# A change to a kernel

A Trainium2 kernel in Tile. Each change is traced through the code before it is run; then its result is given, and at the end why.

## The inputs

From the reference program:

~~~python
D_MODEL = 1024
BATCH = 1
SEQ = 512
DEPTH = 2
GRID_W = 64
CTX_LEN = 256
EPS = 1e-6
F32 = jnp.float32
W_SSM = 256
SSM_GROUP = 16
SSM_GROUPS = W_SSM // SSM_GROUP
SSM_STATE = 64
W_LRU = 256
LRU_BLOCKS = 8
LRU_BLOCK = W_LRU // LRU_BLOCKS
LRU_CONV = 4
LRU_PAD = (2, 1)
LRU_C = 8.0
DA_HEADS = 4
DA_HEAD = 32
DA_VDIM = 2 * DA_HEAD
W_DA = DA_HEADS * DA_VDIM
ROPE_BASE = 10000.0
Q_BLOCK = 128
LAMBDA_INIT_BASE = 0.8
LAMBDA_INIT_AMP = 0.6
LAMBDA_INIT_RATE = 0.3
GLA_HEADS = 4
GLA_DK = 32
GLA_DV = 64
W_GLA = GLA_HEADS * GLA_DV
GLA_RANK = 16
GLA_TAU = 16.0
GLA_CHUNK = 64
N_BRANCH = 4
W_BRANCH = 256
D_FF = 2816
FFN_CONV = 3
FFN_PAD = (1, 1)
IN_TOTAL = sum(s for _, s in IN_LAYOUT)
ALL_PIECES = tuple(n for n, _ in IN_LAYOUT)
CTX_STATE_PIECES = ('ssm_u', 'lru_x', 'da_k', 'da_v', 'gla_k', 'gla_v', 'gla_a')
kernel_name = 'hybrid_gated_s5_rglru_diffattn_gla_dit'
~~~

The reference program's inputs, by name, type and shape:

~~~text
x: float32 [1, 512, 1024]
c: float32 [1, 1024]
ctx: float32 [1, 256, 1024]
c_ctx: float32 [1024]
w_ada: float32 [2, 1024, 6144]
b_ada: float32 [2, 6144]
norm1_g: float32 [2, 1024]
norm2_g: float32 [2, 1024]
w_in: float32 [2, 1024, 6432]
ssm_lam_re: float32 [2, 2, 16, 64]
ssm_lam_im: float32 [2, 2, 16, 64]
ssm_log_step: float32 [2, 2, 16]
ssm_b_re: float32 [2, 2, 16, 64, 16]
ssm_b_im: float32 [2, 2, 16, 64, 16]
ssm_c_re: float32 [2, 2, 16, 16, 64]
ssm_c_im: float32 [2, 2, 16, 16, 64]
ssm_d: float32 [2, 256]
ssm_w_glu: float32 [2, 256, 256]
lru_conv_w: float32 [2, 4, 256]
lru_conv_b: float32 [2, 256]
lru_wr: float32 [2, 2, 8, 32, 32]
lru_br: float32 [2, 2, 256]
lru_wi: float32 [2, 2, 8, 32, 32]
lru_bi: float32 [2, 2, 256]
lru_lam: float32 [2, 2, 256]
da_q_norm: float32 [2, 32]
da_k_norm: float32 [2, 32]
da_lam: float32 [2, 4, 32]
da_out_norm: float32 [2, 64]
gla_wa2: float32 [2, 2, 16, 128]
gla_ba: float32 [2, 2, 128]
gla_out_norm: float32 [2, 64]
w_branch: float32 [2, 4, 256, 1024]
w_out: float32 [2, 1024, 1024]
w_up: float32 [2, 1024, 5632]
ffn_conv_w: float32 [2, 3, 2816]
ffn_conv_b: float32 [2, 2816]
w_down: float32 [2, 2816, 1024]
~~~

## The kernel

This version passes the check below. Parts that the changes do not touch are left out, as marked.

~~~python
import math
from contextlib import ExitStack, nullcontext
import concourse.bass as bass
import concourse.tile as tile
from concourse import mybir
from concourse._compat import with_exitstack
F32 = mybir.dt.float32
F32R = mybir.dt.float32r
I32 = mybir.dt.int32
AF = mybir.ActivationFunctionType
ALU = mybir.AluOpType
AX = mybir.AxisListType
PSUM = bass.MemoryType.PSUM
DRAM = bass.MemoryType.DRAM
P = 128
D = 1024
KT = 8
NLAT = 512
NCTX = 256
T = NLAT + NCTX
DEPTH = 2
DFF = 2816
FT = DFF // P
EPS = 1e-6
LRU_C = 8.0
DA_HEAD = 32
GLA_DK = 32
NCH = T // 8
LN2_HI = 0.693145751953125
LN2_LO = 1.42860676533018e-06
TWO_PI = (6.28125, 0.0019350051879882812, 3.019916e-07)
MAGIC = 12582912.0
MIXER_FIRST = 1000000
PREP_LAST = 2000
DA_AHEAD = 2
EARLY = 6
VEC = (('b_ada', 48), ('norm1', 8), ('norm2', 8), ('ffn_w', 66), ('ffn_b', 22),
       ('lru_cw', 8), ('lru_cb', 2), ('lru_br', 4), ('lru_bi', 4), ('lru_lam', 4),
       ('q_g', 1), ('k_g', 1), ('da_out', 1), ('gla_ba', 2), ('gla_out', 1), ('da_lam', 4),
       ('lam_re', 16), ('lam_im', 16), ('log_step', 16))
VOFF = {}
NV = 0
for _n, _s in VEC:
    VOFF[_n] = (NV, _s)
    NV += _s
ORDER = ('x', 'cT', 'w_ada', 'w_in', 'w_v', 'w_ga', 'w_branch', 'w_out', 'w_up', 'w_down', 'vec',
         's5_b', 's5_c', 's5_d', 'w_glu', 'lru_w', 'gla_wa2', 'consts', 'masks', 'rope', 'cmask')
CONST = (('ident', 128), ('ones', 1), ('bo32', 128), ('bo64', 128), ('eye16', 16), ('sel', 2), ('hm', 4))
COFF = {}
NC = 0
for _n, _s in CONST:
    COFF[_n] = (NC, _s)
    NC += _s
def f32(ap):
    return ap.bitcast(F32)
@with_exitstack
def backbone(ctx, tc, xT, cT, w_ada, w_in, w_v, w_ga, w_branch, w_out, w_up, w_down, vec,
             s5_b, s5_c, s5_d, w_glu, lru_w, gla_wa2, consts, masks, rope, cmask, out, dbg=None):
    nc = tc.nc
    dbg = dbg or {}
    cpool = ctx.enter_context(tc.tile_pool(name="const", bufs=1))
    hp = ctx.enter_context(tc.tile_pool(name="hp", bufs=1))
    wp = ctx.enter_context(tc.tile_pool(name="wp", bufs=3))
    gp_ = ctx.enter_context(tc.tile_pool(name="gp", bufs=25))
    sp = ctx.enter_context(tc.tile_pool(name="sp", bufs=3))
    dp = ctx.enter_context(tc.tile_pool(name="dp", bufs=1, space=DRAM))
    psum = ctx.enter_context(tc.tile_pool(name="psum", bufs=1, space=PSUM))
    def X(name):
        return gp_.tile([P, T], F32, tag="xa", name=name, bufs=8)
    def Y(name, dt=F32):
        return gp_.tile([P, T], dt, tag="y", name=name, bufs=4)
    def Z(name, shape=None, dt=F32):
        return gp_.tile(shape or [P, T], dt, tag="z", name=name, bufs=8)
    def G(name, shape=None, dt=F32):
        return gp_.tile(shape or [P, T], dt, tag="m", name=name, bufs=8)
    def H(name, shape=None, dt=F32):
        return gp_.tile(shape or [P, 512], dt, tag="h", name=name, bufs=6)
    def Q(name, shape=None, dt=F32):
        return gp_.tile(shape or [P, 256], dt, tag="q", name=name, bufs=5)
    def S(name, n, dt=F32, bufs=2):
        return sp.tile([P, n], dt, tag=name, name=name, bufs=bufs)
    def PF(name):
        return psum.tile([P, 512], F32, tag="f", name=name, bufs=3)
    def PS(name):
        return psum.tile([P, 512], F32, tag="s", name=name, bufs=2)
    def P3(name):
        return psum.tile([P, 3, 512], F32, tag="w", name=name, bufs=1)
    def dump(name, ap):
        if name in dbg:
            n = ap.shape[1] if name[1:2] in "hx" or name[0] in "h" else ap.shape[1]
            if "1_" in name and name[0] != "h":
                n = NLAT
            nc.sync.dma_start(dbg[name][:, :n], ap[:, :n])
    c_raw = cpool.tile([P, KT, 2], F32, name="c_raw")
    nc.sync.dma_start(c_raw, cT)
    vt = [cpool.tile([P, NV], F32, name=f"vec{l}") for l in range(DEPTH)]
    for l in range(DEPTH):
        nc.sync.dma_start(vt[l], vec[l])
    cst = cpool.tile([P, NC], F32, name="cst")
    nc.sync.dma_start(cst, consts)
    def C(n):
        o, s = COFF[n]
        return cst[:, o:o + s]
    msk = cpool.tile([P, 2, P], I32, name="msk")
    ident = C('ident')
    epsc = cpool.tile([P, 1], F32, name="epsc")
    nc.vector.memset(epsc, EPS)
    tiny = cpool.tile([P, 1], F32, name="tiny")
    nc.vector.memset(tiny, 1e-30)
    def V(l, name):
        o, n = VOFF[name]
        return vt[l][:, o:o + n]
    cs = cpool.tile([P, KT, 32], F32, name="cs")
    nc.vector.memset(cs, 0.0)
    csig = cpool.tile([P, KT, 2], F32, name="csig")
# ... lines 116 to 118 left out
    for l in range(DEPTH):
        t = cpool.tile([P, 3, 4], F32, name=f"lru_s{l}")
        nc.scalar.activation(t[:, 0, :], V(l, 'lru_lam'), AF.Abs)
        lru_s.append([t[:, i, :] for i in range(3)])
    for l in range(DEPTH):
        nc.scalar.activation(lru_s[l][0], lru_s[l][0], AF.Exp, scale=-1.0)
    for l in range(DEPTH):
        nc.scalar.activation(lru_s[l][0], lru_s[l][0], AF.Ln, bias=1.0)
    for l in range(DEPTH):
        hsc, hbr, hbi = lru_s[l]
        nc.vector.tensor_scalar_min(hbr, V(l, 'lru_lam'), 0.0)
# ... lines 130 to 133 left out
    LAT = (0, NLAT)
    CTX = (NLAT, T)
    last = [None]
    def load_raw(src, nk=KT, cols=P, tag="wraw"):
        t = wp.tile([P, nk, cols], F32, tag=tag, name="wraw", bufs=3)
        last[0] = nc.sync.dma_start(t, src).ins
        return t
    def after():
        return tc.issue_after(last[0])
    def load_split(src, nk=KT, cols=P):
        raw = load_raw(src, nk, cols)
        hi = wp.tile([P, nk, cols], F32R, tag="whi", name="whi", bufs=3)
        lo = wp.tile([P, nk, cols], F32R, tag="wlo", name="wlo", bufs=3)
        nc.scalar.copy(hi, raw)
        nc.vector.tensor_sub(lo, raw, f32(hi))
        return hi, lo
    def split(u, hi, lo, lo_t, hi_t, scale=None, eng=None):
        if scale is None:
            nc.scalar.copy(hi[:, lo_t:hi_t], u[:, lo_t:hi_t])
            nc.vector.tensor_sub(lo[:, lo_t:hi_t], u[:, lo_t:hi_t], f32(hi[:, lo_t:hi_t]))
        else:
            nc.scalar.activation(hi[:, lo_t:hi_t], u[:, lo_t:hi_t], AF.Copy, scale=scale)
            nc.vector.scalar_tensor_tensor(lo[:, lo_t:hi_t], u[:, lo_t:hi_t], scale, f32(hi[:, lo_t:hi_t]),
                                           op0=ALU.mult, op1=ALU.subtract)
    def proj(name, w, act, sg, use, c0=0, cut=None):
        whi, wlo = w
        n = len(act)
        for (a, b) in sg:
            ps = PF(name)
            step = cut or b - a
            for c in range(a, b, step):
                d = c + step
                for k in range(n):
                    hi, lo = act[k]
                    for (wt, x_, st, sp_) in ((whi, hi, k == 0, False), (whi, lo, False, False),
                                              (wlo, hi, False, k == n - 1)):
                        nc.tensor.matmul(ps[:, c - a:d - a], wt[:, k, c0:c0 + P], x_[:, c:d], start=st, stop=sp_)
            use(ps[:, 0:b - a], a, b)
    def proj_all(name, loads, act, parts, use, tail=2):
        n = len(loads)
        ws = {}
        for m in range(n - tail):
            w = load_split(*loads[m])
            proj(name, w, act, parts, lambda ps, a, b: use(m, ps, a, b))
        ws = [load_split(*loads[m]) for m in range(n - tail, n)]
        for pt in parts:
            for i, m in enumerate(range(n - tail, n)):
                proj(name, ws[i], act, [pt], lambda ps, a, b: use(m, ps, a, b))
    def proj_tok(l, which, h, name):
        vt_ = [Z(f"{name}{i}", [P, 3, 256]) for i in range(2)]
        w2 = [load_split(w_v[l, which][:, 4 * i:4 * i + 4, :], nk=4, cols=256) for i in range(2)]
        for tt in range(T // P):
            ps = PF("ps_v" + name)
            for k in range(KT):
                hi, lo = h[k]
                whi, wlo = w2[k // 4]
                for (a, wt, st, sp_) in ((hi, whi, k == 0, False), (lo, whi, False, False), (hi, wlo, False, k == KT - 1)):
                    nc.tensor.matmul(ps[:, 0:256], a[:, tt * P:(tt + 1) * P], wt[:, k % 4, :], start=st, stop=sp_)
            nc.scalar.copy(vt_[tt // 3][:, tt % 3, :], ps[:, 0:256])
        return vt_
    def mmf(name, terms, sg, use):
        for (a, b) in sg:
            ps = PS(name)
            for i, (lhsT, rhs) in enumerate(terms):
                nc.tensor.matmul(ps[:, 0:b - a], lhsT, rhs[:, a:b], start=i == 0, stop=i == len(terms) - 1)
            use(ps[:, 0:b - a], a, b)
    mods = [cpool.tile([P, 48, 2], F32, name=f"mod{l}") for l in range(DEPTH)]
    def ada(l, pairs, first=False):
        mod = mods[l]
        def close(pr, ps, sb, prev):
            if ps is None:
                ps = PF("ps_ac")
            for j in range(2):
                with tc.issue_after(prev) if prev is not None else nullcontext():
                    nc.tensor.matmul(ps[:, 2 * P + 2 * j:2 * P + 2 * j + 2], sb[:, j * P:(j + 1) * P], C('sel'),
                                     start=True, stop=True)
            b0 = pr // KT * 2 * KT + pr % KT
            b = slice(b0, b0 + KT + 1, KT)
            nc.vector.tensor_tensor(mod[:, b, :], ps[:, 2 * P:2 * P + 4].rearrange("p (a b) -> p a b", b=2),
                                    V(l, 'b_ada')[:, b].unsqueeze(2).broadcast_to([P, 2, 2]), op=ALU.add)
        pend = None
        for i, pr in enumerate(pairs):
            ps = PF("ps_ada")
            for j in range(2):
                raw = load_raw(w_ada[l, pr, j], nk=4, cols=2 * P, tag=("wraw", "whi", "wlo")[(2 * i + j) % 3] if first else "wraw")
                for g in range(4):
                    mi = nc.tensor.matmul(ps[32 * g:32 * g + 32, 0:2 * P], cs[:, 4 * j + g, :], raw[:, g, :],
                                          start=j == 0, stop=j == 1, tile_position=(0, 32 * g))
                if j == 0 and first:
                    yield mi.ins
            if first:
                sb = gp_.tile([P, 2 * P], F32, tag="gate", name="adas", bufs=2)
            else:
                sb = S("adas", 2 * P)
            nc.scalar.copy(sb, ps[:, 0:2 * P])
            if first:
                if pend is not None:
                    close(*pend, mi.ins)
                pend = (pr, ps, sb)
                yield mi.ins
            else:
                yield
                close(pr, ps, sb, None)
                yield
        if pend is not None:
            close(*pend, None)
    FIRST = range(KT)
    REST = range(KT, 3 * KT)
    def norm_mod(l, x, g, sh, sc, parts, marks=(None, None)):
        mod = mods[l]
        A = S("modA", 16)
        A3 = A.rearrange("p (k i) -> p k i", i=2)
        for k in range(KT):
            nc.vector.tensor_scalar(A3[:, k, :], mod[:, sc * KT + k, :], 1.0, g[:, k:k + 1], ALU.add, ALU.mult)
        res = []
        for k in range(KT):
            hi = hp.tile([P, T], F32R, tag=f"hh{k}", name="hi")
            lo = hp.tile([P, T], F32R, tag=f"hl{k}", name="lo")
            res.append((hi, lo))
        pn = P3("ps_n")
        acc = None
        for k in range(KT):
            sq = G("sq")
            for (a, b) in parts:
                nc.scalar.activation(sq[:, a:b], x[k][:, a:b], AF.Square)
                if acc is not None:
                    nc.vector.tensor_add(sq[:, a:b], acc[:, a:b], sq[:, a:b])
            acc = sq
            if k == KT - 1:
                warm = S("n_warm", 1)
                nc.scalar.activation(warm, sq[:, 0:1], AF.Sqrt)
        ms, rs, nw = S("n_ms", 6), S("n_rs", 6), S("n_nw", 6)
        pr = {}
        for i, (a, b) in enumerate(parts):
            t0, t1 = a // P, b // P
            pt = pn[:, 0, :] if i == 0 else PS("ps_n")
            for t in range(t0, t1):
                with tc.issue_after(marks[0]) if marks[0] is not None else nullcontext():
                    nc.tensor.matmul(pt[:, t:t + 1], acc[:, t * P:(t + 1) * P], C('ones'), start=True, stop=True)
            mv, rv, nv = ms[:, t0:t1], rs[:, t0:t1], nw[:, t0:t1]
            nc.vector.tensor_scalar(mv, pt[:, t0:t1], 1.0 / D, EPS, ALU.mult, ALU.add)
            nc.scalar.activation(rv, mv, AF.Sqrt)
            nc.vector.reciprocal(rv, rv)
            nc.vector.tensor_mul(nv, rv, rv)
            nc.vector.tensor_mul(nv, nv, mv)
            nc.vector.tensor_scalar(nv, nv, -0.5, 1.5, ALU.mult, ALU.add)
            nc.vector.tensor_mul(rv, rv, nv)
            pb = PS("ps_n") if i else None
            for t in range(t0, t1):
                pr[t] = (pb if i else pn[:, 1 + t // 4, :], (t - t0) % 4 * P)
                with tc.issue_after(marks[1]) if marks[1] is not None else nullcontext():
                    nc.tensor.matmul(pr[t][0][:, pr[t][1]:pr[t][1] + P], rs[:, t:t + 1].broadcast_to([P, P]), ident,
                                     start=True, stop=True)
        for (a, b) in parts:
            cuts = [(max(a, c), min(b, d), i) for i, (c, d) in enumerate((LAT, CTX)) if max(a, c) < min(b, d)]
            for k in range(KT):
                hi, lo = res[k]
                full = G("full")
                for (c, d, i) in cuts:
                    pb, o = pr[c // P]
                    nc.vector.tensor_mul(full[:, c:d], x[k][:, c:d], pb[:, o:o + d - c])
                    nc.scalar.activation(full[:, c:d], full[:, c:d], AF.Identity, scale=A3[:, k, i:i + 1],
                                         bias=mod[:, sh * KT + k, i:i + 1])
                nc.scalar.copy(hi[:, a:b], full[:, a:b])
                nc.vector.tensor_sub(lo[:, a:b], full[:, a:b], f32(hi[:, a:b]))
        return res
    def group_rstd(src, bo, n, sg, name):
        a, b = sg[0][0], sg[-1][1]
        sq = G(name + "sq")
        nc.scalar.activation(sq[:, a:b], src[:, a:b], AF.Square)
        r = G(name + "rs")
        def use(ps, a, b):
            nc.scalar.activation(r[:, a:b], ps, AF.Ln, bias=epsc, scale=1.0 / n)
        mmf(name + "ss", [(bo, sq)], sg, use)
        nc.scalar.activation(r[:, a:b], r[:, a:b], AF.Exp, scale=-0.5)
        return r
# ... lines 310 to 324 left out
    def cmul(o_re, o_im, a_re, a_im, b_re, b_im, t1, t2, neg_im=False):
        tt = nc.vector.tensor_tensor
        tt(t1, a_re, b_re, op=ALU.mult)
        tt(t2, a_im, b_im, op=ALU.mult)
        tt(o_re, t1, t2, op=ALU.subtract)
        tt(t1, a_re, b_im, op=ALU.mult)
        tt(t2, a_im, b_re, op=ALU.mult)
        tt(o_im, t1, t2, op=ALU.add)
    s5w = []
    for l in range(DEPTH):
        s5w.append(dict(
            win=dp.tile([2, 2, P, 8 * P], F32, name=f"s5win{l}"),
            wout=dp.tile([2, 2, P, 8 * P], F32, name=f"s5wout{l}"),
            k=dp.tile([2, P, 240], F32, name=f"s5k{l}"),
            ph=dp.tile([2, 2, P, 8 * NCH], F32, name=f"s5ph{l}"),
            r8=cpool.tile([P, 16], F32, name=f"s5r8{l}")))
    def first():
        return tc.high_priority(offset=MIXER_FIRST)
    def s5_prep(l):
        W = s5w[l]
# ... lines 345 to 367 left out
        pw = sp.tile([P, 2, 9, 16], F32, tag="p_pw", name="p_pw", bufs=1)
# ... lines 369 to 383 left out
        px = sp.tile([P, 2, 2, 16], F32, tag="p_px", name="p_px", bufs=1)
# ... lines 385 to 406 left out
        for d in range(2):
# ... lines 408 to 413 left out
            L = 1
            cur = 0
            while L < NCH:
# ... lines 417 to 422 left out
                if L < NCH:
                    o = 1 - cur
                    s8 = slice(d * 8, d * 8 + 8)
                    cmul(px[:, o, 0, s8], px[:, o, 1, s8], px[:, cur, 0, s8], px[:, cur, 1, s8],
                         px[:, cur, 0, s8], px[:, cur, 1, s8], t1[:, s8], t2[:, s8])
# ... lines 428 to 431 left out
        for hf in range(2):
            kps = []
            for d in range(2):
# ... lines 435 to 455 left out
                def pwb(ri, n, rev):
                    t = pw[:, ri, 0:n, o:o + 4]
                    t = t.rearrange("p k g -> p g k")
                    if rev:
                        t = t[:, :, ::-1]
                    return t
                for g in range(4):
# ... lines 463 to 468 left out
                    v.tensor_tensor(cli[:, g], cr, pi, op=ALU.mult)
                    v.tensor_tensor(u2[:, g], ci, pr, op=ALU.mult)
                    if g % 2:
                        yield
# ... lines 473 to 482 left out
                for g in range(4):
                    for ri, cl in ((0, clr), (1, cli)):
                      with first():
                        nc.tensor.matmul(kp[32 * g:32 * g + 32, 0:P], bd[:, ri, g, :],
                                         cl[:, g, k0:k0 + 8, :].rearrange("p k c -> p (k c)"),
# ... lines 488 to 495 left out
                for ri, bl, sgn in ((0, blr, ALU.subtract), (1, bli, ALU.add)):
                    for g in range(4):
                        pr = pwb(0, 8, d == 0)[:, g].unsqueeze(2).broadcast_to([P, 8, 16])
                        pi = pwb(1, 8, d == 0)[:, g].unsqueeze(2).broadcast_to([P, 8, 16])
                        b0 = bb[:, 0, g].unsqueeze(1).broadcast_to([P, 8, 16])
                        b1 = bb[:, 1, g].unsqueeze(1).broadcast_to([P, 8, 16])
                        v.tensor_tensor(bl[:, g], b0, pr if ri == 0 else pi, op=ALU.mult)
                        v.tensor_tensor(u1[:, g], b1, pi if ri == 0 else pr, op=ALU.mult)
                    v.tensor_tensor(bl, bl, u1, op=sgn)
                    yield
                    pt = P3("ps_bt")[:, 0, :]
                    for g in range(4):
                      with first():
                        nc.tensor.transpose(pt[:, g * P:(g + 1) * P], bl[:, g].rearrange("p k c -> p (k c)"), ident)
                    wt = H("wint")
# ... lines 511 to 519 left out
            mi = v.tensor_add(kt[:, 7, :], f3[:, 0, :], b3[:, 7, :])
            with tc.issue_after(mi.ins):
                v.tensor_tensor(dd, dd, C('eye16'), op=ALU.mult)
            v.tensor_add(kt[:, 7, :], kt[:, 7, :], dd)
            nc.gpsimd.dma_start(W['k'][hf], kt.rearrange("p k c -> p (k c)"))
            yield
    def s5_u(l, h, sg_all):
        ud = dp.tile([2, 8, 16, 8, NCH], F32, name=f"s5u{l}")
        for i in range(2):
            w = load_split(w_in[l, 0 * 2 + i])
            us = Z("us", [P, 8, NCH])
            def use(ps, a, b):
                nc.scalar.copy(us[:, :, a // 8:b // 8], ps.rearrange("p (j s) -> p s j", s=8))
            proj("ps_u", w, h, sg_all, use)
            nc.sync.dma_start(ud[i].rearrange("g c s j -> (g c) (s j)"), us.rearrange("p s j -> p (s j)"))
        return ud
    def s5_mix(l, ud, lat_only):
        W = s5w[l]
        e = NLAT if lat_only else T
        nj = e // 8
        U = [Z(f"U{i}", [P, 8, NCH]) for i in range(2)]
        for i in range(2):
            nc.sync.dma_start(U[i], ud[i].rearrange("g c s j -> (c s) g j"))
        yd = dp.tile([2, 8, 16, 2, 4, NCH], F32, name=f"s5y{l}")
        pieces = [[(slice(1, 33), slice(64, 96)), (slice(33, 96), slice(0, 63))],
                  [(slice(1, 96), slice(95, 0, -1))]]
        outs = [[(slice(0, 64), slice(32, 96)), (slice(64, 96), slice(0, 32))],
                [(slice(0, 96), slice(95, None, -1))]]
        v = nc.vector
        fl = lambda t: t.rearrange("p g n -> p (g n)")
        def pair(name):
            t = G(name, [P, 2, 4, NCH])
            return t, t[:, 0], t[:, 1]
# ... lines 553 to 592 left out
        def readout(hf, hs):
# ... lines 594 to 600 left out
            for g in range(4):
                tt_ = Q("toep", [P, 2, P])
                for g2 in range(2):
                    kv = W['k'][hf, g * 32 + g2 * 16:g * 32 + g2 * 16 + 16, 7 * 16:7 * 16 + P]
                    kv = bass.AP(kv.tensor, kv.offset, [kv.ap[0], (-16, 8), kv.ap[1]])
                    nc.sync.dma_start(tt_[:, g2, :], kv)
                toep.append(tt_)
            py = [PS("ps_y") for _ in range(2)]
            prev = [None, None]
            for g in range(4):
                for g2 in range(2):
                    gi = (hf * 4 + g) * 2 + g2
                    q = slice(64 * g2, 64 * g2 + 64)
                    pv = py[g2][:, g * NCH:(g + 1) * NCH]
                    with (tc.issue_after(prev[g2]) if prev[g2] is not None else nullcontext()):
                        for d in (1, 0):
                            for ri in range(2):
                                nc.tensor.matmul(pv, wo[d * 2 + ri][q, g * P:(g + 1) * P], hs[d][ri][q, g, :],
                                                 start=d == 1 and ri == 0, stop=False)
                        mi = nc.tensor.matmul(pv, toep[g][:, g2, :], U[gi // 8][:, gi % 8, :], start=False, stop=True)
                    prev[g2] = mi.ins
            ysb = G("ysb", [P, 2, 4, NCH])
            for g2 in range(2):
# ... lines 624 to 637 left out
            yf = G("yf", [P, 8, NCH])
            nc.sync.dma_start(yf[:, :, :nj], yd[i].rearrange("t c a g j -> (c a g) t j")[:, :, :nj])
            z = G("s5z")
            nc.scalar.activation(z[:, :e].rearrange("p (j t) -> p t j", t=8), yf[:, :, :nj], AF.Gelu_apprx_tanh)
            zs.append(z)
        wg = H("wglu", [P, 2, 256])
        nc.sync.dma_start(wg, w_glu[l])
        sg = [LAT] if lat_only else [LAT, CTX]
        res = []
        for m in range(2):
            t = G("s5t")
            def use(ps, a, b):
                nc.scalar.activation(t[:, a:b], ps, AF.Tanh, scale=0.5)
            mmf("ps_glu", [(wg[:, k, m * P:(m + 1) * P], zs[k]) for k in range(2)], sg, use)
            v.scalar_tensor_tensor(t[:, :e], t[:, :e], 1.0, zs[m][:, :e], op0=ALU.add, op1=ALU.mult)
            hi, lo = Y("yhi", dt=F32R), Y("ylo", dt=F32R)
            split(t, hi, lo, 0, e, scale=0.5)
            res.append((hi, lo))
            yield
        return res
    def lru_in(l, h, sg_all, sg):
        v = nc.vector
        e = sg[-1][1]
        cw, cb = V(l, 'lru_cw'), V(l, 'lru_cb')
        xcs, gys = [], []
        for i in range(2):
            w = load_split(w_in[l, 2 + i])
            xc = Z("xc")
            def use(ps, a, b):
                nc.scalar.activation(xc[:, a:b], ps, AF.Identity, scale=cw[:, i * 4 + 2:i * 4 + 3], bias=cb[:, i:i + 1])
                for k, off in ((0, -2), (1, -1), (3, 1)):
                    lo_, hi_ = max(a, a - off), min(b, b - off)
                    v.scalar_tensor_tensor(xc[:, lo_:hi_], ps[:, lo_ + off - a:hi_ + off - a],
                                           cw[:, i * 4 + k:i * 4 + k + 1], xc[:, lo_:hi_], op0=ALU.mult, op1=ALU.add)
            proj("ps_lx", w, h, sg_all, use)
            xcs.append(xc)
        for i in range(2):
            w = load_split(w_in[l, 4 + i])
            gy = Z("gy")
            proj("ps_ly", w, h, sg, lambda ps, a, b: nc.scalar.activation(gy[:, a:b], ps, AF.Gelu_apprx_tanh))
            gys.append(gy)
        return xcs, gys
    def lru_mix(l, xcs, gys, lat_only):
        v = nc.vector
        e = NLAT if lat_only else T
        hsc, hbr, hbi = lru_s[l]
        res = []
        for i in range(2):
            hsum = None
            for d in range(2):
                c = d * 2 + i
                wt = sp.tile([P, 2, P], F32, tag="lruw", name="lruw", bufs=2)
                nc.sync.dma_start(wt, lru_w[l, d, i])
                tr, ti, a, th = G("tr"), G("ti"), G("la"), G("lth")
                dst = (tr, ti)
                bb_ = (hbr, hbi)
                for j in range(2):
                    pw_ = PS("ps_ri")
                    nc.tensor.matmul(pw_, wt[:, j, :], xcs[i][:, 0:NLAT], start=True, stop=True)
                    nc.scalar.activation(dst[j][:, 0:NLAT], pw_, AF.Tanh, scale=0.5, bias=bb_[j][:, c:c + 1])
                pw_ = PS("ps_ri")
                for j in range(2):
                    nc.tensor.matmul(pw_[:, j * NCTX:(j + 1) * NCTX], wt[:, j, :], xcs[i][:, NLAT:T], start=True, stop=True)
                for j in range(2):
                    nc.scalar.activation(dst[j][:, NLAT:T], pw_[:, j * NCTX:(j + 1) * NCTX], AF.Tanh, scale=0.5,
                                         bias=bb_[j][:, c:c + 1])
                nc.scalar.activation(th, tr, AF.Tanh, scale=hsc[:, c:c + 1], bias=hsc[:, c:c + 1])
                nc.scalar.activation(a, tr, AF.Exp, scale=hsc[:, c:c + 1], bias=hsc[:, c:c + 1])
                nc.scalar.activation(tr, a, AF.Square)
                v.scalar_tensor_tensor(th, tr, 1.0, th, op0=ALU.add, op1=ALU.mult)
                nc.scalar.activation(th, th, AF.Sqrt, scale=-0.25, bias=tiny)
                v.scalar_tensor_tensor(ti, ti, 1.0, xcs[i], op0=ALU.add, op1=ALU.mult)
                v.tensor_mul(ti, ti, th)
                hh = G("lh")
                if d == 0:
                    v.tensor_tensor_scan(hh[:, NLAT:T], a[:, NLAT:T], ti[:, NLAT:T], 0.0, ALU.mult, ALU.add)
                    v.tensor_tensor_scan(hh[:, 0:NLAT], a[:, 0:NLAT], ti[:, 0:NLAT], hh[:, T - 1:T], ALU.mult, ALU.add)
                    hsum = hh
                else:
                    v.tensor_tensor_scan(hh[:, ::-1], a[:, ::-1], ti[:, ::-1], 0.0, ALU.mult, ALU.add)
                    v.tensor_add(hsum[:, :e], hsum[:, :e], hh[:, :e])
                yield
            v.tensor_mul(hsum[:, :e], hsum[:, :e], gys[i][:, :e])
            hi, lo = Y("yhi", dt=F32R), Y("ylo", dt=F32R)
            split(hsum, hi, lo, 0, e)
            res.append((hi, lo))
            yield
        return res
    def da_qk(l, h, i, sg_all, sg):
        qk = []
        for which, base, s_ in (("q", 6, sg), ("k", 8, sg_all)):
            w = load_split(w_in[l, base + i])
            z = Z("dz" + which)
            proj("ps_" + which, w, h, s_, lambda ps, a, b: nc.scalar.copy(z[:, a:b], ps))
            qk.append(z)
        return qk
    def da_prep(l, i, qk, sg, qgs, rp):
        v = nc.vector
        stk = []
        for which, z, s_, gain in (("q", qk[0], sg, qgs), ("k", qk[1], [LAT, CTX], V(l, 'k_g'))):
# ... lines 738 to 748 left out
            dd = dp.tile([4, 2, 32, T], F32, name=f"dstk{l}{i}{which}")
# ... lines 750 to 753 left out
    def da_stack(stk, hh, sg):
# ... lines 755 to 769 left out
        return res
    def da_mix(l, qks, vt_, lat_only):
        v = nc.vector
        e = NLAT if lat_only else T
        sg = [LAT] if lat_only else [LAT, CTX]
        lam_init = 0.8 - 0.6 * math.exp(-0.3 * l)
        lp = V(l, 'da_lam')
        pr = S("d_pr", 2)
        v.tensor_mul(pr[:32], lp[:32].rearrange("p (a b) -> p a b", b=2)[:, :, 0],
                     lp[:32].rearrange("p (a b) -> p a b", b=2)[:, :, 1])
        pl = PS("ps_lam")
        nc.tensor.matmul(pl[:, 0:2], C('ones')[:32].broadcast_to([32, P]), pr[:32], start=True, stop=True)
        le = S("d_le", 2)
        nc.scalar.copy(le, pl[:, 0:2])
# ... lines 784 to 822 left out
        def values(hd, qt, k0, l2, ps_):
# ... lines 824 to 830 left out
            for (t0, t1) in (((0, 4), (4, 6)) if k0 == 0 else ((4, 6),)):
# ... lines 832 to 836 left out
                for kt in range(t0, t1):
                    wT[kt] = w_[:, (kt - t0) * P:(kt - t0 + 1) * P]
            rows = slice(64 * (hd % 2), 64 * (hd % 2) + 64)
            po = PS("ps_o")
            for kt in range(k0 // P, 6):
# ... lines 842 to 845 left out
        def finish():
            nonlocal o
            if pend[0][1] == 0 and pend[0][0] % 2 == 0:
                o = G("do")
            values(*pend[0])
            if pend[0][1] == e // P - 1 and pend[0][0] % 2 == 1:
                res.append(da_out(l, o, og, e, sg))
            del pend[0]
# ... lines 854 to 863 left out
    def da_out(l, o, og, e, sg):
        r = group_rstd(o, C('bo64'), 64, sg, "do")
        nc.vector.scalar_tensor_tensor(o[:, :e], o[:, :e], og, r[:, :e], op0=ALU.mult, op1=ALU.mult)
        hi, lo = Y("yhi", dt=F32R), Y("ylo", dt=F32R)
        split(o, hi, lo, 0, e)
        return hi, lo
    def gla_in(l, h, sg_all, sg):
        e = sg[-1][1]
        ga = Z("ga")
        w = load_raw(w_ga[l], cols=32)
        for (a, b) in sg_all:
            ps = PF("ps_ga")
            for k in range(KT):
                hi, lo = h[k]
                g = k % 4
                q = slice(32 * g, 32 * g + 32)
                for x_, st, sp_ in ((hi, k < 4, False), (lo, False, k >= 4)):
                    nc.tensor.matmul(ps[q, 0:b - a], w[:, k, :], f32(x_)[:, a:b], start=st, stop=sp_, tile_position=(0, 32 * g))
            nc.scalar.copy(ga[:, a:b], ps[:, 0:b - a])
        w = load_split(w_in[l, 12])
        q = Z("gq")
        proj("ps_gq", w, h, sg, lambda ps, a, b: nc.scalar.activation(q[:, a:b], ps, AF.Copy, scale=GLA_DK ** -0.5))
        w = load_split(w_in[l, 13])
        k = Z("gk")
        proj("ps_gk", w, h, sg_all, lambda ps, a, b: nc.scalar.copy(k[:, a:b], ps))
        vt_ = proj_tok(l, 1, h, "gv")
        sgs = []
        for i in range(2):
            w = load_split(w_in[l, 16 + i])
            t = Z("gsg")
            def use(ps, a, b):
                nc.scalar.activation(t[:, a:b], ps, AF.Tanh, scale=0.5)
                nc.vector.scalar_tensor_tensor(t[:, a:b], t[:, a:b], 1.0, ps, op0=ALU.add, op1=ALU.mult)
            proj("ps_gg", w, h, sg, use)
            sgs.append(t)
        return ga, q, k, vt_, sgs
    def gla_mix(l, ga, q, k, vt_, sgs, lat_only):
        v = nc.vector
        e = NLAT if lat_only else T
        sg = [LAT] if lat_only else [LAT, CTX]
        wa = Q("g_wa", [P, 2, P])
# ... lines 905 to 912 left out
            def use(ps, a, b):
                nc.scalar.activation(t[:, a:b], ps, AF.Abs, bias=ba[:, d:d + 1])
                v.tensor_scalar(m[:, a:b], ps, ba[:, d:d + 1], 0.0, ALU.add, ALU.min)
# ... lines 916 to 965 left out
        def scores(tt):
            As = []
            for d in range(2):
# ... lines 969 to 975 left out
                A = H("gA")
# ... lines 977 to 990 left out
        def values(tt, A, sb_):
            po = PS("ps_go")
            prev = None
            for pr_ in range(2):
                for cc in range(2):
                    oc = pr_ * P + cc * 64
                    c = tt * 2 + cc
                    with (tc.issue_after(prev) if prev is not None else nullcontext()):
                        for d in range(2):
                            nc.tensor.matmul(po[:, oc:oc + 64],
                                             sb_[d][:, cc, 2 * pr_:2 * pr_ + 2, :].rearrange("p h v -> p (h v)"),
                                             dirs[d][0][:, c * 64:c * 64 + 64], start=d == 0, stop=False)
                        for hh in range(2):
                            h = 2 * pr_ + hh
                            mi = nc.tensor.matmul(po[64 * hh:64 * hh + 64, oc:oc + 64],
                                                  vt_[tt // 3][:, tt % 3, 64 * h:64 * h + 64],
                                                  A[:, h * P + cc * 64:h * P + cc * 64 + 64], start=False, stop=True)
                    prev = mi.ins
            for i in range(2):
                nc.scalar.copy(o[i][:, tt * P:(tt + 1) * P], po[:, i * P:(i + 1) * P])
        pend = None
        for tt in range(e // P):
            nxt = scores(tt)
            if pend is not None:
                values(*pend)
            pend = nxt
            yield
        values(*pend)
# ... lines 1019 to 1027 left out
        return res
    def drain(gen):
        while True:
            try:
                next(gen)
            except StopIteration as s:
                return s.value
    def chain(*gens):
        for g in gens:
            yield from g
    def zipgen(main, fill, n):
        for _ in main:
            for _ in range(n):
                next(fill, None)
            yield
    def weave(main, fill, n=1, flush=True):
        val = None
        while True:
            try:
                next(main)
            except StopIteration as st:
                val = st.value
                break
            for _ in range(n):
                next(fill, None)
        if flush:
            for _ in fill:
                pass
        return val
    def gate(l, b, m, h, sg, t):
        w = load_split(w_in[l, 18 + b * 8 + m])
        proj("ps_g", w, h, sg, lambda ps, a, b: nc.scalar.activation(t[:, a:b], ps, AF.Tanh, scale=0.5))
        return t
    def merge_branch(l, b, h, y, acc, sg, first, gates=()):
        v = nc.vector
        wb = None
        for m in range(KT):
# ... lines 1065 to 1068 left out
            else:
                t = gate(l, b, m, h, sg, gp_.tile([P, T], F32, tag="gate", name="gate", bufs=2))
            if first:
                acc.append(X("acc"))
            def use(ps, a, b):
                dst = acc[m] if first else t
                v.scalar_tensor_tensor(dst[:, a:b], t[:, a:b], 1.0, ps, op0=ALU.add, op1=ALU.mult)
                if not first:
                    v.tensor_add(acc[m][:, a:b], acc[m][:, a:b], t[:, a:b])
            proj("ps_p", wb, y, sg, use, c0=(m % 4) * P)
            yield
    def out_proj(l, acc, x, sg, parts):
        e = sg[-1][1]
        hs = []
        for k in range(KT):
            hi = hp.tile([P, T], F32R, tag=f"hh{k}", name="hi")
            lo = hp.tile([P, T], F32R, tag=f"hl{k}", name="lo")
            split(acc[k], hi, lo, 0, e, scale=0.5)
            hs.append((hi, lo))
        def use(m, ps, a, b):
            i = 0 if a < NLAT else 1
            nc.vector.scalar_tensor_tensor(x[m][:, a:b], ps, mods[l][:, 2 * KT + m, i:i + 1], x[m][:, a:b],
                                           op0=ALU.mult, op1=ALU.add)
        proj_all("ps_wo", [(w_out[l, m],) for m in range(KT)], hs, parts, use)
    def ffn(l, h, x, sg, side):
        e = sg[-1][1]
        v = nc.vector
        groups = [(0, 6), (6, 12), (12, 17), (17, 22)]
        cw, cb = V(l, 'ffn_w'), V(l, 'ffn_b')
        for (f0, f1) in groups:
            us = []
            for f in range(f0, f1):
                wg = load_split(w_up[l, f, 1])
                y = Y("fy")
                def use(ps, a, b):
                    n = b - a
                    nc.scalar.activation(y[:, a:b], ps, AF.Identity, scale=cw[:, f * 3 + 1:f * 3 + 2], bias=cb[:, f:f + 1])
                    v.scalar_tensor_tensor(y[:, a + 1:b], ps[:, 0:n - 1], cw[:, f * 3:f * 3 + 1],
                                           y[:, a + 1:b], op0=ALU.mult, op1=ALU.add)
                    v.scalar_tensor_tensor(y[:, a:b - 1], ps[:, 1:n], cw[:, f * 3 + 2:f * 3 + 3],
                                           y[:, a:b - 1], op0=ALU.mult, op1=ALU.add)
                proj("ps_fg", wg, h, sg, use, cut=256 if f == 0 else None)
                nc.scalar.activation(y[:, :e], y[:, :e], AF.Gelu_apprx_tanh)
                wa = load_split(w_up[l, f, 0])
                proj("ps_fa", wa, h, sg, lambda ps, a, b: v.tensor_mul(y[:, a:b], ps, y[:, a:b]))
                hi, lo = Z("uhi", dt=F32R), G("ulo", dt=F32R)
                split(y, hi, lo, 0, e)
                us.append((hi, lo))
                side()
            def use(m, ps, a, b):
                i = 0 if a < NLAT else 1
                v.scalar_tensor_tensor(x[m][:, a:b], ps, mods[l][:, 5 * KT + m, i:i + 1], x[m][:, a:b],
                                       op0=ALU.mult, op1=ALU.add)
            proj_all("ps_fd", [(w_down[l, m][:, f0:f1, :], f1 - f0) for m in range(KT)], us, sg, use,
                     2 if f1 == FT else 0)
    def mixer(gen):
        with tc.high_priority(offset=MIXER_FIRST):
            return drain(gen)
    x = [X(f"x{k}") for k in range(KT)]
    for k in range(KT):
        nc.sync.dma_start(x[k], xT[k])
    nc.sync.dma_start(msk, masks)
    prep = s5_prep(0)
    next(prep)
    marks = list(ada(0, FIRST, True))
    sg_all = [LAT, CTX]
    for l in range(DEPTH):
        lat_only = l == DEPTH - 1
        sg = [LAT] if lat_only else sg_all
        if l == 0:
            h = norm_mod(l, x, V(l, 'norm1'), 0, 1, [(0, T)], (marks[3], marks[5]))
        else:
            with first():
                h = norm_mod(l, x, V(l, 'norm1'), 0, 1, sg_all)
        for k in range(KT):
            dump(f"h{l}_{k}", f32(h[k][0]))
        if l == 0:
            xd = xT
        else:
            xd = dp.tile([KT, P, T], F32, name="x_spill")
            for k in range(KT):
                nc.gpsimd.dma_start(xd[k][:, :NLAT], x[k][:, :NLAT])
        if l == 0:
            with tc.high_priority(offset=-PREP_LAST):
                drain(prep)
        rest = ada(l, REST)
        acc = []
        li = lru_in(l, h, sg_all, sg)
        yl = mixer(lru_mix(l, *li, lat_only))
        ud = s5_u(l, h, sg_all)
        gi = gla_in(l, h, sg_all, sg)
        yg = mixer(gla_mix(l, *gi, lat_only))
        ys = mixer(s5_mix(l, ud, lat_only))
        drain(zipgen(merge_branch(l, 1, h, yl, acc, sg, True), rest, 1))
        qk0 = da_qk(l, h, 0, sg_all, sg)
        dv = proj_tok(l, 0, h, "dv")
        qk1 = da_qk(l, h, 1, sg_all, sg)
        yd_ = mixer(da_mix(l, (qk0, qk1), dv, lat_only))
        drain(zipgen(merge_branch(l, 3, h, yg, acc, sg, False), rest, 1))
        drain(zipgen(merge_branch(l, 0, h, ys, acc, sg, False), rest, 1))
        early = [gate(l, 2, m, h, sg, H("gate")) for m in range(EARLY if lat_only else 0)]
        drain(zipgen(merge_branch(l, 2, h, yd_, acc, sg, False, early), rest, 1))
        drain(rest)
        for nm, yy in (("yb", yl), ("yd", yg), ("yc", yd_), ("ya", ys)):
            for i in range(2):
                dump(f"{nm}{l}_{i}", f32(yy[i][0]))
        e = sg[-1][1]
        x = [X(f"x{k}") for k in range(KT)]
        with after():
            for k in range(KT):
                nc.sync.dma_start(x[k][:, :e], xd[k][:, :e])
        parts = [(0, 256), (256, NLAT)] if lat_only else sg_all
        out_proj(l, acc, x, sg, parts)
        for k in range(KT):
            dump(f"xm{l}_{k}", x[k])
        with first():
            h = norm_mod(l, x, V(l, 'norm2'), 3, 4, parts)
        if l + 1 < DEPTH:
            nxt = ada(l + 1, FIRST)
            side = lambda: next(nxt, None)
            with tc.high_priority(offset=-PREP_LAST):
                drain(s5_prep(l + 1))
        else:
            side = lambda: None
        ffn(l, h, x, sg, side)
        for k in range(KT):
            dump(f"xo{l}_{k}", x[k])
    for k in range(KT):
        nc.sync.dma_start(out[k], x[k][:, :NLAT])
OUT_SHAPE = (KT, P, NLAT)
def constants():
    import numpy as np
    f = np.float32
    c = {}
    c['ident'] = np.eye(P, dtype=f)
    c['ones'] = np.ones((P, 1), f)
    i = np.arange(P)
    c['bo32'] = (i[:, None] // 32 == i[None] // 32).astype(f)
    c['bo64'] = (i[:, None] // 64 == i[None] // 64).astype(f)
    row = np.repeat(np.arange(NLAT // 64), 64).astype(f)
    col = np.tile(np.arange(64), NLAT // 64).astype(f)
    inv = (1.0 / (10000.0 ** (np.arange(0, 16, 2, dtype=f) / f(16)))).astype(f)
    dd = i % 32
    ang = np.where((dd < 16)[:, None], row[None] * inv[dd % 8][:, None], col[None] * inv[dd % 8][:, None]).astype(f)
    cosn = np.cos(ang).astype(f)
    sinn = (np.sin(ang) * np.where(dd % 16 < 8, -1.0, 1.0)[:, None]).astype(f)
    t = np.arange(T)
    cm = np.broadcast_to((t % 64 != 0).astype(f), (P, T))
    c['eye16'] = (i[:, None] % 16 == np.arange(16)[None]).astype(f)
    c['sel'] = (i[:, None] % 32 == np.arange(2)[None]).astype(f)
    c['hm'] = (i[:, None] // 32 == np.arange(4)[None]).astype(f)
    cc = np.concatenate([c[n] for n, _ in CONST], axis=1)
    j, q = i[:, None], i[None]
    same = j // 64 == q // 64
    m = np.stack([same & (j <= q), same & (j >= q)], axis=1).astype(np.int32)
    return cc, m, np.stack([cosn, sinn]), cm
def pack(inp):
    import numpy as np
    g = {k: np.asarray(v) for k, v in inp.items()}
    L = DEPTH
    A = {}
    tok = np.concatenate([g['x'][0], g['ctx'][0]], axis=0)
    A['xT'] = tok.T.reshape(KT, P, T)
    A['cT'] = np.stack([g['c'][0], g['c_ctx']], axis=-1).reshape(KT, P, 2).transpose(1, 0, 2)
    def blk(w, cols=P):
        _, K, Cc = w.shape
        return w.reshape(L, K // P, P, Cc // cols, cols).transpose(0, 3, 2, 1, 4)
    A['w_ada'] = g['w_ada'].reshape(L, 2, 4, P, 3, 2, KT, P).transpose(0, 4, 6, 1, 3, 2, 5, 7).reshape(L, 24, 2, P, 4, 2 * P)
    wi = g['w_in']
    f = np.arange(256).reshape(2, 8, 16)
    py = f.reshape(2, 4, 2, 16).transpose(0, 3, 2, 1).reshape(-1)
    A['w_in'] = blk(np.concatenate([wi[:, :, :2304], wi[:, :, 2336:]], axis=2))
    A['w_v'] = np.stack([blk(wi[:, :, 1280:1536], 256)[:, 0], blk(wi[:, :, 1792:2048], 256)[:, 0]], axis=1)
    A['w_ga'] = blk(wi[:, :, 2304:2336], 32)[:, 0]
    wb = g['w_branch'].copy()
    wb[:, 0] = wb[:, 0][:, py]
    A['w_branch'] = wb.reshape(L, 4, 2, P, 2, 512).transpose(0, 1, 4, 3, 2, 5)
    A['w_out'] = blk(g['w_out'])
    A['w_up'] = g['w_up'].reshape(L, KT, P, 2, FT, P).transpose(0, 4, 3, 2, 1, 5)
    A['w_down'] = blk(g['w_down'])
    def fm(v):
        return v.reshape(L, -1, P).transpose(0, 2, 1)
    def rep(v):
        return np.tile(v, (1, P // v.shape[1]))[:, :, None]
    def s5v(v):
        return v.reshape(L, 2, 8, P).transpose(0, 3, 1, 2).reshape(L, P, 16)
    lam4 = np.zeros((L, P, 4), np.float32)
    lam4[:, :32] = g['da_lam'].transpose(0, 2, 1)
    parts = {
        'b_ada': fm(g['b_ada']), 'norm1': fm(g['norm1_g']), 'norm2': fm(g['norm2_g']),
        'ffn_w': g['ffn_conv_w'].transpose(0, 2, 1).reshape(L, FT, P, 3).transpose(0, 2, 1, 3).reshape(L, P, 66),
        'ffn_b': fm(g['ffn_conv_b']),
        'lru_cw': g['lru_conv_w'].transpose(0, 2, 1).reshape(L, 2, P, 4).transpose(0, 2, 1, 3).reshape(L, P, 8),
        'lru_cb': fm(g['lru_conv_b']), 'lru_br': fm(g['lru_br'].reshape(L, -1)),
        'lru_bi': fm(g['lru_bi'].reshape(L, -1)), 'lru_lam': fm(g['lru_lam'].reshape(L, -1)),
        'q_g': rep(g['da_q_norm']), 'k_g': rep(g['da_k_norm']), 'da_out': rep(g['da_out_norm']),
        'gla_ba': g['gla_ba'].transpose(0, 2, 1), 'gla_out': rep(g['gla_out_norm']), 'da_lam': lam4,
# ... lines 1266 to 1269 left out
    def s5m(re, im):
        z = np.stack([re, im], axis=2)
        z = z.reshape(L, 2, 2, 2, 4, 2, 64, 16)
        return z.transpose(0, 1, 3, 5, 6, 2, 4, 7).reshape(L, 2, 2, P, 2, 4, 16)
    A['s5_b'] = s5m(g['ssm_b_re'], g['ssm_b_im'])
    A['s5_c'] = s5m(g['ssm_c_re'].transpose(0, 1, 2, 4, 3), g['ssm_c_im'].transpose(0, 1, 2, 4, 3))
    d = g['ssm_d'].reshape(L, 8, 2, 1, 16)
    A['s5_d'] = np.broadcast_to(d, (L, 8, 2, 16, 16)).reshape(L, 2, P, 16).transpose(0, 2, 1, 3)
    A['w_glu'] = g['ssm_w_glu'][:, py][:, :, py].reshape(L, 2, P, 256).transpose(0, 2, 1, 3)
    lw = np.zeros((L, 2, 2, P, 2, P), np.float32)
    for t, nm in enumerate(('lru_wr', 'lru_wi')):
# ... lines 1281 to 1283 left out
    A['lru_w'] = lw
    wa = np.zeros((L, 32, 2, P), np.float32)
    for dd in range(2):
        wa[:, 16 * dd:16 * dd + 16, dd] = g['gla_wa2'][:, dd]
    A['gla_wa2'] = np.tile(wa, (1, 4, 1, 1))
    A['consts'], A['masks'], A['rope'], A['cmask'] = constants()
    return {k: np.ascontiguousarray(v) for k, v in A.items()}
def kernel(**inputs):
# ... lines 1292 to 1299 left out
    for name, a in packed.items():
        arrays[f"in_{name}_dram"] = a
        args.append(nc.dram_tensor(f"in_{name}_dram", a.shape, _mybir.dt.from_np(a.dtype), kind="ExternalInput").ap())
    o = nc.dram_tensor("out_0_dram", OUT_SHAPE, F32, kind="ExternalOutput").ap()
    with _tile.TileContext(nc, schedule_with_timeline_sim=True) as tc:
        backbone(tc, *args, o)
    r = _run(nc, [arrays], core_ids=[0])
    got = r.results[0]["out_0_dram"]
    return _np.ascontiguousarray(got.reshape(D, NLAT).T).reshape(1, NLAT, D)
~~~

## The check

Each version is built for the chip and then run in the instruction-level simulator with its race detector on. The run must end, and the outputs must be finite and agree with the reference within bounds. A version can fail by a data race, a semaphore race, a deadlock, NaN or inf, wrong values, a read of memory that it has not written, or a refusal by the build. The simulator fills memory that was never written with NaN and refuses most reads of bytes that still belong to an earlier tile. Tile gives a tile its slot at its first write; tiles of one tag take their slots in the order in which the code first writes them, while other ready work may be reordered; a deadlock over slots is found when the kernel is built.

## Change 1, to the kernel above

~~~diff
--- before.py
+++ after.py
@@ -34,10 +34,15 @@
 PREP_LAST = 2000
 DA_AHEAD = 2
 EARLY = 6
+FILL1 = 1
+PREP_EARLY = 6
+FILL2 = 2
 VEC = (('b_ada', 48), ('norm1', 8), ('norm2', 8), ('ffn_w', 66), ('ffn_b', 22),
        ('lru_cw', 8), ('lru_cb', 2), ('lru_br', 4), ('lru_bi', 4), ('lru_lam', 4),
        ('q_g', 1), ('k_g', 1), ('da_out', 1), ('gla_ba', 2), ('gla_out', 1), ('da_lam', 4),
        ('lam_re', 16), ('lam_im', 16), ('log_step', 16))
+PAIRS = ([(k, KT + k) for k in range(KT)] + [(2 * KT + k, 2 * KT + k + 1) for k in range(0, KT, 2)]
+         + [(3 * KT + k, 4 * KT + k) for k in range(KT)] + [(5 * KT + k, 5 * KT + k + 1) for k in range(0, KT, 2)])
 VOFF = {}
 NV = 0
 for _n, _s in VEC:
@@ -207,8 +212,8 @@
                 with tc.issue_after(prev) if prev is not None else nullcontext():
                     nc.tensor.matmul(ps[:, 2 * P + 2 * j:2 * P + 2 * j + 2], sb[:, j * P:(j + 1) * P], C('sel'),
                                      start=True, stop=True)
-            b0 = pr // KT * 2 * KT + pr % KT
-            b = slice(b0, b0 + KT + 1, KT)
+            b0, b1 = PAIRS[pr]
+            b = slice(b0, b1 + 1, b1 - b0)
             nc.vector.tensor_tensor(mod[:, b, :], ps[:, 2 * P:2 * P + 4].rearrange("p (a b) -> p a b", b=2),
                                     V(l, 'b_ada')[:, b].unsqueeze(2).broadcast_to([P, 2, 2]), op=ALU.add)
         pend = None
@@ -238,7 +243,8 @@
         if pend is not None:
             close(*pend, None)
     FIRST = range(KT)
-    REST = range(KT, 3 * KT)
+    REST = range(KT, 20)
+    LAST = range(20, 24)
     def norm_mod(l, x, g, sh, sc, parts, marks=(None, None)):
         mod = mods[l]
         A = S("modA", 16)
@@ -659,7 +665,7 @@
         v = nc.vector
         e = sg[-1][1]
         cw, cb = V(l, 'lru_cw'), V(l, 'lru_cb')
-        xcs, gys = [], []
+        xcs, gys, end = [], [], [None]
         for i in range(2):
             w = load_split(w_in[l, 2 + i])
             xc = Z("xc")
@@ -667,8 +673,9 @@
                 nc.scalar.activation(xc[:, a:b], ps, AF.Identity, scale=cw[:, i * 4 + 2:i * 4 + 3], bias=cb[:, i:i + 1])
                 for k, off in ((0, -2), (1, -1), (3, 1)):
                     lo_, hi_ = max(a, a - off), min(b, b - off)
-                    v.scalar_tensor_tensor(xc[:, lo_:hi_], ps[:, lo_ + off - a:hi_ + off - a],
-                                           cw[:, i * 4 + k:i * 4 + k + 1], xc[:, lo_:hi_], op0=ALU.mult, op1=ALU.add)
+                    end[0] = v.scalar_tensor_tensor(xc[:, lo_:hi_], ps[:, lo_ + off - a:hi_ + off - a],
+                                                    cw[:, i * 4 + k:i * 4 + k + 1], xc[:, lo_:hi_],
+                                                    op0=ALU.mult, op1=ALU.add).ins
             proj("ps_lx", w, h, sg_all, use)
             xcs.append(xc)
         for i in range(2):
@@ -676,7 +683,7 @@
             gy = Z("gy")
             proj("ps_ly", w, h, sg, lambda ps, a, b: nc.scalar.activation(gy[:, a:b], ps, AF.Gelu_apprx_tanh))
             gys.append(gy)
-        return xcs, gys
+        return xcs, gys, end[0]
     def lru_mix(l, xcs, gys, lat_only):
         v = nc.vector
         e = NLAT if lat_only else T
@@ -1148,13 +1155,20 @@
             xd = dp.tile([KT, P, T], F32, name="x_spill")
             for k in range(KT):
                 nc.gpsimd.dma_start(xd[k][:, :NLAT], x[k][:, :NLAT])
+        rest = ada(l, REST)
+        acc = []
+        if l > 0:
+            for _ in range(FILL1):
+                next(rest)
         if l == 0:
             with tc.high_priority(offset=-PREP_LAST):
+                for _ in range(PREP_EARLY):
+                    next(prep)
+        li = lru_in(l, h, sg_all, sg)
+        if l == 0:
+            with tc.high_priority(offset=-PREP_LAST), tc.issue_after(li[2]):
                 drain(prep)
-        rest = ada(l, REST)
-        acc = []
-        li = lru_in(l, h, sg_all, sg)
-        yl = mixer(lru_mix(l, *li, lat_only))
+        yl = mixer(lru_mix(l, *li[:2], lat_only))
         ud = s5_u(l, h, sg_all)
         gi = gla_in(l, h, sg_all, sg)
         yg = mixer(gla_mix(l, *gi, lat_only))
@@ -1183,14 +1197,14 @@
             dump(f"xm{l}_{k}", x[k])
         with first():
             h = norm_mod(l, x, V(l, 'norm2'), 3, 4, parts)
+        nxt = chain(ada(l, LAST), *([ada(l + 1, FIRST)] if l + 1 < DEPTH else []))
+        for _ in range(FILL2):
+            next(nxt)
         if l + 1 < DEPTH:
-            nxt = ada(l + 1, FIRST)
-            side = lambda: next(nxt, None)
             with tc.high_priority(offset=-PREP_LAST):
                 drain(s5_prep(l + 1))
-        else:
-            side = lambda: None
-        ffn(l, h, x, sg, side)
+        ffn(l, h, x, sg, lambda: next(nxt, None))
+        drain(nxt)
         for k in range(KT):
             dump(f"xo{l}_{k}", x[k])
     for k in range(KT):
@@ -1233,7 +1247,8 @@
     def blk(w, cols=P):
         _, K, Cc = w.shape
         return w.reshape(L, K // P, P, Cc // cols, cols).transpose(0, 3, 2, 1, 4)
-    A['w_ada'] = g['w_ada'].reshape(L, 2, 4, P, 3, 2, KT, P).transpose(0, 4, 6, 1, 3, 2, 5, 7).reshape(L, 24, 2, P, 4, 2 * P)
+    wa = g['w_ada'].reshape(L, 2, 4, P, 6 * KT, P)[:, :, :, :, np.array(PAIRS).reshape(-1)].reshape(L, 2, 4, P, 24, 2, P)
+    A['w_ada'] = wa.transpose(0, 4, 1, 3, 2, 5, 6).reshape(L, 24, 2, P, 4, 2 * P)
     wi = g['w_in']
     f = np.arange(256).reshape(2, 8, 16)
     py = f.reshape(2, 4, 2, 16).transpose(0, 3, 2, 1).reshape(-1)
~~~

### Trace

1. The hunks in order.
- Constants: `FILL1 = 1`, `PREP_EARLY = 6`, `FILL2 = 2`, and `PAIRS`, 24 pairs of column blocks of `mod`.
- `close`: the slice `b` into `mod` and `b_ada` comes from `PAIRS[pr]`.
- `REST` shrinks to 8..19, and `LAST` is 20..23.
- `lru_in` (three hunks): records and returns the last VectorE convolution instruction.
- Layer start: `rest` is created earlier. Layer 1 runs one step of it before `lru_in`. Layer 0 runs six steps of `prep`, then `lru_in`, then the remainder under `issue_after(li[2])`. Tags include wraw, f, adas, z, h, w.
- FFN: `nxt` chains `ada(l, LAST)` with the next layer's FIRST. Two steps run ahead, and `drain(nxt)` follows `ffn`.
- `pack`: `w_ada` is gathered by `PAIRS`.

2. `PAIRS` by hand, KT = 8.
- 0..7: (k, 8+k).
- 8..11: (16,17), (18,19), (20,21), (22,23).
- 12..19: (24+k, 32+k).
- 20..23: (40,41), (42,43), (44,45), (46,47).

Each of the 48 blocks appears once. For pr = 0, `slice(0, 9, 8)` gives 0 and 8. For pr = 8, `slice(16, 18, 1)` gives 16 and 17. For pr = 23, `slice(46, 48, 1)` gives 46 and 47. Each is two blocks, so the shape `[P, 2, 2]` holds and the indices stay below 48.

3. Does the packing agree? `reshape(L, 2, 4, P, 48, P)` splits the 1024 rows as (j, g, p) and the 6144 columns as 48 blocks. The index on axis 4 orders the blocks by pair, and the reshape gives (L, j, g, p, pr, 2, P). `transpose(0, 4, 1, 3, 2, 5, 6)` gives (L, pr, j, p, g, 2, P), which `w_ada[l, pr, j]` loads as `[P, 4, 256]`. Column half j of `sb` is block `PAIRS[pr][j]`, and `close` writes it to entry j of `mod[:, b, :]`. Host and kernel agree. The new name `wa` is reassigned later by `wa = np.zeros(...)`, after `A['w_ada']` is formed.

4. Who reads which block, and when?
- norm1 reads 0..15 (FIRST).
- `out_proj` reads `2 * KT + m` = 16..23 (pairs 8..11).
- norm2 with `3, 4` reads 24..39 (pairs 12..19). `drain(rest)` is traced before both of these readers.
- The `use` of `ps_fd` reads `mods[l][:, 5 * KT + m, i:i + 1]` = 40..47, now written by LAST.

So the open question is whether LAST closes before the first `proj_all("ps_fd", ...)`.

5. Count the steps. With `first=False`, each pair yields twice: `yield`, `close(pr, ps, sb, None)`, `yield`. Step 1 loads pair 20, and step 2 closes it. Steps 3 and 4 handle pair 21, steps 5 and 6 pair 22, and steps 7 and 8 pair 23. `FILL2` supplies steps 1 and 2. The first group is `(0, 6)`, with `side()` at the end of each f, which supplies steps 3..8. Step 8, after f = 5, writes blocks 46 and 47, and `proj_all` for group 0 is traced after it. The count is exact: 2 + 6 = 8, with nothing spare. All reads of 40..47 follow their writes in trace order, so Tile records the read-after-write dependencies.

6. The next layer's FIRST. In layer 0, f = 6..21 give 16 more calls, steps 9..24. `chain` passes into `ada(1, FIRST)` at step 9, and 8 pairs need 16 steps. Step 24 closes pair 7. `drain(nxt)` then finds nothing left, since `pend` stays None. norm1 of layer 1 finds blocks 0..15 written. In layer 1, `next(nxt, None)` returns None from step 9 on. The bare `next(nxt)` calls for FILL2 have 8 yields available.

7. Does tag f (bufs=3) block while a pair is open? A `ps_ada` tile stays live from the odd step to its `close`.
- FFN: pair 21 opens after f = 0 and closes after f = 1. During f = 1, the `ps_fg` and `ps_fa` tiles each get released after their own `use`, so two slots rotate.
- `drain(s5_prep(l + 1))` runs after step 2, with no pair open.
- In the FIRST phase, odd steps fall after f = 6, 8, 10, and closes after f = 7, 9, 11. The group ends at f = 11 (step 14) and f = 21 (step 24) are closed. The end at f = 16 is step 19, which is open across `ps_fd`, again with two slots left.

Each close matmul needs only `sb` and `C('sel')`, not a new f slot, because `ps` is not None.

8. FILL1 holds pair 8 of layer 1 much longer. It opens before `lru_in`, and step 2 comes in the first `zipgen(merge_branch(...), rest, 1)`. In between, `lru_in`, `s5_u`, `gla_in` and `proj_tok` use `PF` one tile at a time, each read out by its `use` or copy. Two slots carry them. `raw` is released after its matmuls, so wraw is not held. `sb` takes one of two adas slots. The previous adas tile (pair 7) was closed in step 24, and the next is written at step 3, after the close. The printed mixer lines use `PS` and `P3`. The left-out lines of `gla_mix` and `s5_mix` are not visible, so a demand there for three live f tiles cannot be checked.

9. PSUM flags of the held tile. The close matmuls use `start=True` on columns 256..259 of the tile's own bank. The Trainium skill, page "PSUM — Partial Sum Buffer", states that a first matmul clears the written-bits of the bank, not the data. The group in columns 0..255 has finished and been copied to `sb` before the close, because the close reads `sb`. While the tile is live, no other tile shares its bank.

10. The `rest` count: 12 pairs need 24 steps. The four merges give up to 32 calls through `next(fill, None)`, and `drain(rest)` finishes any remainder.

11. The split of `prep` in layer 0. One `next(prep)` ran at the start and six more run bare. The printed yields alone exceed this: per (hf, d), two from `if g % 2` and two in the `ri` loop, over four combinations. So no StopIteration occurs. The question is whether tiles left open after step 7 starve `lru_in`. `lru_in` needs four z slots of eight, wraw/whi/wlo, and f. The earlier yields of `s5_prep` lie in left-out lines, so the tiles open at the cut are not visible. In the printed lines, prep uses `sp` tiles with their own tags, `P3` and `H`, and `lru_in` touches none of these.

12. Can `issue_after(li[2])` form a cycle? It places prep's later VectorE work behind the last convolution instruction of `xc` 1. That instruction depends on `h`, on the `w_in[0, 3]` split, on an f slot and on a z slot. All of these are traced before the remaining prep work and read nothing it writes. The edge therefore points forward in trace order. `lru_mix` gets `li[:2]`, the same two lists as before, and `s5_mix` still reads `W` after `drain(prep)`. No printed wait is removed, and no tile or tag is added.

13. Weighing. No printed line gives a certain fault. The riskiest new access is the read of `mods[l][:, 5 * KT + m, ...]` for m = 6, 7 in the first `ps_fd` group. It is closed by `FILL2 = 2` together with the six `side()` calls of group `(0, 6)`, which trace the eighth step first. The remaining risk is a slot deadlock at build time, from the prep cut or from the f slot held in layer 1, and both depend on unseen lines. The forecast is a pass.

Verdict before the run: it passes the check (chance of passing: 77 in 100).

### Result

The version passed the check.

## Why change 1 passed

A near version read memory that it had not written, or went out of bounds:

~~~text
RuntimeError: Attempt to read data for sbuf tensor mod0_111 (id: 17) accessed memory that's uninitialized
~~~

From that version to this one:

~~~diff
--- before.py
+++ after.py
@@ -35,6 +35,7 @@
 DA_AHEAD = 2
 EARLY = 6
-FILL1 = 4
-FILL2 = 1
+FILL1 = 1
+PREP_EARLY = 6
+FILL2 = 2
 VEC = (('b_ada', 48), ('norm1', 8), ('norm2', 8), ('ffn_w', 66), ('ffn_b', 22),
        ('lru_cw', 8), ('lru_cb', 2), ('lru_br', 4), ('lru_bi', 4), ('lru_lam', 4),
@@ -665,5 +666,5 @@
         e = sg[-1][1]
         cw, cb = V(l, 'lru_cw'), V(l, 'lru_cb')
-        xcs, gys = [], []
+        xcs, gys, end = [], [], [None]
         for i in range(2):
             w = load_split(w_in[l, 2 + i])
@@ -673,6 +674,7 @@
                 for k, off in ((0, -2), (1, -1), (3, 1)):
                     lo_, hi_ = max(a, a - off), min(b, b - off)
-                    v.scalar_tensor_tensor(xc[:, lo_:hi_], ps[:, lo_ + off - a:hi_ + off - a],
-                                           cw[:, i * 4 + k:i * 4 + k + 1], xc[:, lo_:hi_], op0=ALU.mult, op1=ALU.add)
+                    end[0] = v.scalar_tensor_tensor(xc[:, lo_:hi_], ps[:, lo_ + off - a:hi_ + off - a],
+                                                    cw[:, i * 4 + k:i * 4 + k + 1], xc[:, lo_:hi_],
+                                                    op0=ALU.mult, op1=ALU.add).ins
             proj("ps_lx", w, h, sg_all, use)
             xcs.append(xc)
@@ -682,5 +684,5 @@
             proj("ps_ly", w, h, sg, lambda ps, a, b: nc.scalar.activation(gy[:, a:b], ps, AF.Gelu_apprx_tanh))
             gys.append(gy)
-        return xcs, gys
+        return xcs, gys, end[0]
     def lru_mix(l, xcs, gys, lat_only):
         v = nc.vector
@@ -1154,7 +1156,4 @@
             for k in range(KT):
                 nc.gpsimd.dma_start(xd[k][:, :NLAT], x[k][:, :NLAT])
-        if l == 0:
-            with tc.high_priority(offset=-PREP_LAST):
-                drain(prep)
         rest = ada(l, REST)
         acc = []
@@ -1162,6 +1161,13 @@
             for _ in range(FILL1):
                 next(rest)
+        if l == 0:
+            with tc.high_priority(offset=-PREP_LAST):
+                for _ in range(PREP_EARLY):
+                    next(prep)
         li = lru_in(l, h, sg_all, sg)
-        yl = mixer(lru_mix(l, *li, lat_only))
+        if l == 0:
+            with tc.high_priority(offset=-PREP_LAST), tc.issue_after(li[2]):
+                drain(prep)
+        yl = mixer(lru_mix(l, *li[:2], lat_only))
         ud = s5_u(l, h, sg_all)
         gi = gla_in(l, h, sg_all, sg)
~~~

The tightest place is the count of generator steps before the first `proj_all("ps_fd", ...)`. Its `use` reads `mods[l][:, 5 * KT + m, i:i + 1]`, blocks 40..47, which this change moves to `ada(l, LAST)`, pairs 20..23. With `first=False` a pair takes two steps, `yield` and then `close(pr, ps, sb, None)`, and only `close` writes `mod`. Four pairs need 8 steps. Group `(0, 6)` calls `side()` six times, so `FILL2 = 2` supplies exactly the other two.

The rule is Tile's dependency tracking: Tile orders a read behind the writes traced before it, so each `close` must be traced before its reader.

The near version had `FILL2 = 1`, which gives 1 + 6 = 7 steps. Step 7 runs the matmuls of pair 23 and stops before its `close`. Blocks 46 and 47 are then unwritten when `use` reads them for m = 6 and 7. The message names `mod0_111`, the layer 0 tile, as uninitialized. It does not name the instruction, so the m = 6 read is likely the one refused. `FILL1 = 4` cannot be the cause, since it stands under `if l > 0`. That version on a chip was not run; it would likely scale by stale SBUF bytes.

The trace in hindsight. The forecast was right. Step 5 decided it with the count 2 + 6 = 8, and the near version's message on `mod0_111` fits a count of 7.

Step 8 has one false remark: "The printed mixer lines use `PS` and `P3`". Their printed PSUM tiles come only from `PS`; `P3` is printed in `norm_mod` and `s5_prep`.

Steps 8 and 11 rested on left-out lines of `gla_mix`, `s5_mix` and `s5_prep`. The result settles both doubts: the build found no slot deadlock from the f slot held by pair 8 in layer 1, nor from the cut at `PREP_EARLY = 6`.

To carry over. When a change moves the writer of a tile into a generator advanced by scattered `next` calls, count the calls traced before the first reader against the yields needed to pass the last write, here two per pair.
